# A change to a kernel

A Trainium2 kernel in raw Bass. Each change is traced through the code before it is run; then its result is given, and at the end why.

## The inputs

From the reference program:

~~~python
D_MODEL = 1024
BATCH = 1
SEQ = 2048
DEPTH = 1
HEAD_DIM = 64
ATTN_WIDTH = D_MODEL // 2
N_HEADS = ATTN_WIDTH // HEAD_DIM
N_KV_HEADS = 2
KV_GROUP = N_HEADS // N_KV_HEADS
KV_WIDTH = N_KV_HEADS * HEAD_DIM
WINDOW = 128
ATTN_BLOCK = 128
ROPE_THETA = 10000.0
NEG_INF = -1e30
LRU_WIDTH = D_MODEL - ATTN_WIDTH
LRU_BLOCKS = 8
LRU_BLOCK_DIM = LRU_WIDTH // LRU_BLOCKS
CONV_WIDTH = 4
LRU_C = 8.0
MIX_WIDTH = ATTN_WIDTH + LRU_WIDTH
IN_WIDTH = ATTN_WIDTH + 2 * KV_WIDTH + 2 * LRU_WIDTH
N_EXPERTS = 64
TOP_K = 8
N_GROUPS = 8
TOPK_GROUPS = 4
D_EXPERT = D_MODEL // 4
ROUTED_SCALE = 2.5
MOE_BLOCK = 128
ALPHA = (2.0 * DEPTH) ** 0.25
BETA = (8.0 * DEPTH) ** -0.25
NORM_EPS = 1e-5
kernel_name = "hymba_swa_rglru_moe_deepnorm"
_drawn_inputs = setup_inputs
def setup_inputs(seed: int = 0) -> dict:
    key = jax.random.key(seed)
    ks = jax.random.split(key, 32)
    L = DEPTH
    f32 = jnp.float32
    def nrm(k, shape, scale):
        return jax.random.normal(k, shape, f32) * scale
    u = jax.random.uniform(ks[8], (L, LRU_WIDTH), f32, minval=0.9, maxval=0.999)
    s = u ** (1.0 / LRU_C)
    lam = jnp.log(s) - jnp.log1p(-s)
    return {
        "x": nrm(ks[0], (BATCH, SEQ, D_MODEL), 1.0),
        "w_in": nrm(ks[1], (L, D_MODEL, IN_WIDTH), D_MODEL ** -0.5),
        "conv_w": nrm(ks[2], (L, CONV_WIDTH, LRU_WIDTH), CONV_WIDTH ** -0.5),
        "conv_b": nrm(ks[3], (L, LRU_WIDTH), 0.02),
        "w_rg": nrm(ks[4], (L, LRU_BLOCKS, LRU_BLOCK_DIM, LRU_BLOCK_DIM), LRU_BLOCK_DIM ** -0.5),
        "b_rg": nrm(ks[5], (L, LRU_WIDTH), 0.02),
        "w_ig": nrm(ks[6], (L, LRU_BLOCKS, LRU_BLOCK_DIM, LRU_BLOCK_DIM), LRU_BLOCK_DIM ** -0.5),
        "b_ig": nrm(ks[7], (L, LRU_WIDTH), 0.02),
        "lam": lam,
        "sinks": nrm(ks[9], (L, N_HEADS), 0.5),
        "g_attn": 1.0 + nrm(ks[10], (L, ATTN_WIDTH), 0.02),
        "g_lru": 1.0 + nrm(ks[11], (L, LRU_WIDTH), 0.02),
        "w_out": nrm(ks[12], (L, MIX_WIDTH, D_MODEL), MIX_WIDTH ** -0.5 * BETA),
        "ln1_g": 1.0 + nrm(ks[13], (L, D_MODEL), 0.02),
        "ln1_b": nrm(ks[14], (L, D_MODEL), 0.02),
        "w_router": nrm(ks[15], (L, D_MODEL, N_EXPERTS), D_MODEL ** -0.5),
        "e_bias": nrm(ks[16], (L, N_EXPERTS), 0.01),
        "w_gate": nrm(ks[17], (L, N_EXPERTS, D_MODEL, D_EXPERT), D_MODEL ** -0.5),
        "w_up": nrm(ks[18], (L, N_EXPERTS, D_MODEL, D_EXPERT), D_MODEL ** -0.5),
        "w_down": nrm(ks[19], (L, N_EXPERTS, D_EXPERT, D_MODEL), D_EXPERT ** -0.5 * BETA),
        "ws_gate": nrm(ks[20], (L, D_MODEL, D_EXPERT), D_MODEL ** -0.5),
        "ws_up": nrm(ks[21], (L, D_MODEL, D_EXPERT), D_MODEL ** -0.5),
        "ws_down": nrm(ks[22], (L, D_EXPERT, D_MODEL), D_EXPERT ** -0.5 * BETA),
        "ln2_g": 1.0 + nrm(ks[23], (L, D_MODEL), 0.02),
        "ln2_b": nrm(ks[24], (L, D_MODEL), 0.02),
    }
def setup_inputs(seed=0):
    import zlib
    import numpy as np
    out = dict(_drawn_inputs(seed))
    spreads = {}
    factors = {'b_rg': 4.924, 'b_ig': 4.215, 'sinks': 4.88, 'ln2_g': 2.912, 'ln2_b': 2.849}
    for name, (base, spread) in spreads.items():
        noise = np.random.default_rng([zlib.crc32(name.encode()), seed]).standard_normal(out[name].shape)
        drawn = base * np.exp(spread * noise) if base else spread * noise
        out[name] = __import__('jax').numpy.asarray(drawn.astype(out[name].dtype))
    for name, factor in factors.items():
        out[name] = (out[name] * factor).astype(out[name].dtype)
    return out
~~~

## The kernel

This version passes the check below. Parts that the changes do not touch are left out, as marked.

~~~python
from contextlib import ExitStack
import numpy as np
import concourse.bass as bass
from concourse import mybir
P = 128
D = 1024
SEQ = 2048
TILES = SEQ // P
KC = D // P
HD = 64
HEADS = 8
KVH = 2
ATT = 512
LRU = 512
LC = LRU // P
TAPS = 4
IN_W = 1792
Q_COL, KV_COL, XR_COL, YG_COL = 0, 512, 768, 1280
GROUP = 4
GT = GROUP * P
GROUPS = TILES // GROUP
EXPERTS = 64
TOP_K = 8
EGROUPS = 8
EG_SIZE = EXPERTS // EGROUPS
TOPK_GROUPS = 4
FE = 256
ROUTED_SCALE = 2.5
BLOCKS = SEQ * TOP_K // P + EXPERTS
ROW_W = D + EXPERTS
ROWS = SEQ + P
ALPHA = 2.0 ** 0.25
EPS = 1e-5
NEG = -1e30
LRU_C = 8.0
W_SLOTS = 2
# ... lines 37 to 42 stand in the diff
WORDS = BLOCKS + AHEAD
NEXT_BIT, RANK_BIT, FIRST_BIT = 6, 12, 19
F = mybir.dt.float32
FR = mybir.dt.float32r
I32 = mybir.dt.int32
U32 = mybir.dt.uint32
ALU = mybir.AluOpType
ACT = mybir.ActivationFunctionType
AX = mybir.AxisListType
def carry_wait(eng, passed):
    eng.sem_inc(passed, 1)
class Bank:
    def __init__(self, ctx, nc, name, shape, sem):
        self.tile = ctx.enter_context(nc.psum_tensor(name, shape, F))
        self.full = sem(name + "_full")
        self.done = sem(name + "_done")
# ... lines 59 to 70 left out
def bcast(ap, axis, n):
    pairs = [list(x) for x in ap.ap]
    pairs.insert(axis, [0, n])
    return bass.AP(tensor=ap.tensor, offset=ap.offset, ap=pairs)
def wo_view(raw_gu):
    return raw_gu[:].rearrange("p s k n -> p (s k n)").rearrange("p (k n) -> p k n", n=D)
def mixed_view(raw_d, n):
    return raw_d[:, 0, n, :].rearrange("p (k n) -> p k n", k=KC)
def mixer(nc, x, w_in, conv_w, conv_b, w_rg, b_rg, w_ig, b_ig, lam, sinks, g_attn, g_lru,
          ident, ident_h, cos_h, sin_h, mask_h, maskf_h, split_d, mixed, ssa, ssl,
          w_out, raw_gu, raw_d, wo_hi, wo_lo, shared, early):
    wo_in, wohi_s, wolo_s, mixed_in = early
    spent = []
    with ExitStack() as ctx:
        def sb(name, shape, dt=F):
            return ctx.enter_context(nc.sbuf_tensor(name, shape, dt))
        def sem(name):
            spent.append(nc.alloc_semaphore(name=name))
# ... lines 89 to 101 left out
        rows = sb("rows", [(TAPS + 5) * LC, P])
# ... lines 103 to 106 left out
        sp = sb("sp", [P, 8, LC])
# ... lines 108 to 117 left out
        V = sb("V", [P, GROUP + 1, P])
# ... lines 119 to 122 left out
        mx, nm, ds, es, den, dtot, rden = (small[:, i, :] for i in range(7))
# ... lines 124 to 138 left out
        T = {name: Use(psT[k % 2]) for k, name in enumerate(names)}
# ... lines 140 to 166 left out
        def raw_pieces(b):
            c = b % LC
            if b < LC:
                return [(slice(4 * h, 4 * h + 4), raw_xr[h](slice(0, 4), c)) for h in range(2)]
            if c < 2:
                return [(slice(0, KC), raw_yg01[:, :, c * P:(c + 1) * P])]
            return [(slice(4 * h, 4 * h + 4), raw_yg23[h][:, :, (c - 2) * P:(c - 1) * P]) for h in range(2)]
# ... lines 174 to 224 left out
        def _(sp_):
# ... lines 226 to 242 left out
            def load_wo(q):
                dst = wo_view(raw_gu)[:, 2 * q:2 * q + 2, :]
                if q >= 2:
                    sp_.dma_start(dst, w_out[0, 2 * q * P:(2 * q + 2) * P, :].rearrange("(k p) n -> p k n", p=P)).then_inc(wo_in[q], 16)
                    return
                for j in range(KVH):
                    rows = w_out[0, j * ATT // KVH:(j + 1) * ATT // KVH, :].rearrange("(c d) n -> d c n", d=HD)
                    sp_.dma_start(dst[j * HD:(j + 1) * HD], rows[:, 2 * q:2 * q + 2, :]).then_inc(wo_in[q], 16)
# ... lines 251 to 258 left out
            for h, t_ in enumerate((RG, IG)):
# ... lines 260 to 314 left out
            for n in range(2):
                sp_.dma_start(mixed_view(raw_d, n), mixed[n]).then_inc(mixed_in[n], 16)
# ... lines 317 to 360 left out
        def _(act):
            with nc.allow_non_contiguous_dma("small constants"):
                act.dma_start(lamc, lam[0].rearrange("(c p) -> p c", p=P)).then_inc(ident_lam_in, 16)
                act.dma_start(rows[0:TAPS * LC, :], conv_w[0].rearrange("k (c p) -> (k c) p", p=P)).then_inc(rows_in, 16)
                for i, v in ((0, conv_b), (1, b_rg), (2, b_ig), (4, g_lru)):
                    at = (TAPS + i) * LC
                    act.dma_start(rows[at:at + LC, :], v[0].rearrange("(c p) -> c p", p=P)).then_inc(rows_in, 16)
                at = (TAPS + 3) * LC
                for j in range(KVH):
                    act.dma_start(rows[at:at + LC, j * HD:(j + 1) * HD],
# ... lines 371 to 408 left out
            def sigmoid(name, dst, bias, c, g):
# ... lines 410 to 415 left out
                nc.scalar.activation(dst[:, c, :], u.tile[:], ACT.Sigmoid, bias=bias[:, c:c + 1]).then_inc(u.bank.done, 1)
# ... lines 417 to 451 left out
            def exps(i):
                act.wait_ge(ds_s, i + 1)
                nc.scalar.activation(es, ds, ACT.Exp)
# ... lines 455 to 550 left out
            for c in range(KC):
                act.wait_ge(wo_in[c // 2], 32 if c < 4 else 16)
                nc.scalar.activation(wo_hi[:, c, :], wo_view(raw_gu)[:, c, :], ACT.Copy).then_inc(wohi_s, 1)
            square_o(TILES - 1)
        @block.vector
        def _(dve):
            def low_x(t, g):
                u = T["x", t, g]
                dve.wait_ge(xhi_s, GROUP * g + t + 1)
                at = slice(t * P, (t + 1) * P)
                nc.vector.tensor_tensor(xT[1][:, :, at], u.tile[:], xT[0][:, :, at], ALU.subtract).then_inc(u.bank.done, 1)
# ... lines 562 to 566 left out
            def low_qkv():
                for n in range(4):
                    raw, cols = (raw_q, slice(0, KV_COL)) if n < 2 else (raw_kv, slice(KV_COL, XR_COL))
                    ks = slice(4 * (n % 2), 4 * (n % 2) + 4)
# ... lines 571 to 623 left out
            def gate(c, g):
# ... lines 625 to 630 left out
            def rope_part(part, i):
# ... lines 632 to 642 left out
                last = nc.vector.tensor_tensor(r1[:, :, 1, :], v[:, :, 0, :], s1, ALU.mult)
                if part:
                    if i % GROUP == GROUP - 1:
                        nc.vector.tensor_copy(V[:, 0, :], u.tile[:, P:2 * P])
                    last = nc.vector.tensor_copy(V[:, i % GROUP + 1, :], u.tile[:, P:2 * P])
                last.then_inc(u.bank.done, 1)
# ... lines 649 to 665 left out
            def scores_max(i):
# ... lines 667 to 674 left out
                nc.vector.tensor_tensor(ds, nm, nsink[:], ALU.subtract).then_inc(ds_s, 1)
# ... lines 676 to 706 left out
            for g in range(GROUPS):
# ... lines 708 to 776 left out
                if g < GROUPS - 1:
                    for c in range(LC):
                        gate(c, g)
            scan(GROUPS - 1, range(2, LC))
            divide(TILES - 1)
            for c in range(LC):
                gate(c, GROUPS - 1)
# ... lines 784 to 788 left out
            for c in range(WO_EARLY):
                dve.wait_ge(wohi_s, c + 1)
                nc.vector.tensor_tensor(wo_lo[:, c, :], wo_view(raw_gu)[:, c, :], wo_hi[:, c, :],
# ... lines 792 to 794 left out
        def _(pe):
# ... lines 796 to 822 left out
            def qkv(i):
                t = i % GROUP
                for name, col, n, pieces in (("q", Q_COL, ATT, 2), ("kv", KV_COL, 2 * P, 4)):
# ... lines 826 to 829 left out
                    for p, (w, x_, k) in enumerate(passes):
# ... lines 831 to 921 left out
            def turn_rows():
# ... lines 923 to 926 left out
                nc.tensor.transpose(u.tile[:, 0, 0:n], rows[:], ident[0:n, 0:n]).then_inc(u.bank.full, 1)
# ... lines 928 to 964 left out
class Step:
    def __init__(self, turn, k):
        self.n, self.turn, self.slot = turn * 2 + k, turn + k // 2, k % 2
    def next(self):
        return Step(self.turn, 1) if self.slot == 0 else Step(self.turn, 2)
    def wait(self, eng, sem, behind=0, per=1, of=None):
        eng.wait_ge(sem, (self.n + 1 - behind) * per + ((of - per) if of else 0))
# ... lines 972 to 974 left out
    def wait_slot(self, eng, sems, behind=0, per=1):
        eng.wait_ge(sems[self.slot], (self.turn + 1 - behind) * per)
def nothing(s):
    pass
def two_deep(eng, steps, head, tail):
# ... lines 980 to 992 left out
    last = steps // 2 - 1
    both(Step(last, 1), Step(last, 0))
    for f in tails:
        f(Step(last, 1))
def loads_ahead(eng, steps, load, store, last_store=None):
    load(Step(0, 0))
    with eng.Fori(0, steps // 2 - 2) as i:
        for k in range(2):
            load(Step(i, k + 1))
            store(Step(i, k))
    turn = steps // 2 - 2
    load(Step(turn, 1))
    for n in range(4):
        (store if n < 2 or last_store is None else last_store)(Step(turn, n))
def output_and_route(nc, passed, x, w_out, ln1_g, ln1_b, w_router, e_bias, ident, before_h, mixed, ssa, ssl,
                     htab, hT_d, mask, cum, raw_gu, raw_d, wo_hi, wo_lo, early, prefetch, row_out, hT_out, wt_out, acc, kept_out, spent, ahead, load_consts):
    wohi_s, wolo_s, mixed_in = early[1:]
    s_hi, s_lo, psG, psA, shared_in, hi_s, lo_s, first_in, gu_s = ahead
    HALF = KC // 2
    used_up = []
    routes = [(t, 2) for t in range(0, TILES, 2)]
    with ExitStack() as ctx:
        def sb(name, shape, dt=F):
            return ctx.enter_context(nc.sbuf_tensor(name, shape, dt))
        def ps(name, shape):
            return ctx.enter_context(nc.psum_tensor(name, shape, F))
        def sem(name):
            used_up.append(nc.alloc_semaphore(name=name))
            return used_up[-1]
        wo = wo_view(raw_gu)
        wr = sb("wrouter", [P, KC, EXPERTS])
        before = sb("before", [P, EGROUPS, EGROUPS])
# ... lines 1025 to 1030 left out
        mT = [mixed_view(raw_d, i) for i in range(2)]
# ... lines 1032 to 1162 left out
        def _(act):
# ... lines 1164 to 1187 left out
            def split_high(c):
                if c == 0:
                    act.wait_ge(shared_in, 16 * 3)
                nc.scalar.activation(s_hi[:, 2 * c:2 * c + 2, :], raw_gu[:, 1, 2 * c:2 * c + 2, :], ACT.Copy).then_inc(hi_s, 1)
# ... lines 1192 to 1214 left out
        def _(dve):
# ... lines 1216 to 1257 left out
            def group_scores(r):
# ... lines 1259 to 1263 left out
                for i in range(w):
                    at = slice(i * EGROUPS, (i + 1) * EGROUPS)
                    last = nc.vector.tensor_tensor(sel[:, at, :, :], bcast(s[:, at, :], 2, 2), bcast(b, 2, 2), ALU.add)
                link(last)
                first = sel[:, 0:G, 0, :]
                partner = bass.AP(tensor=first.tensor, offset=first.offset + 1,
# ... lines 1270 to 1281 left out
            def allowed(r):
# ... lines 1283 to 1288 left out
                for i in range(w):
                    last = nc.vector.max(top[:, i, :], msel[:, i, :])
                link(last)
                for i in range(w):
                    last = nc.vector.match_replace(out=rep[:, i, :], in_to_replace=top[:, i, :], in_values=msel[:, i, :],
                                                   imm_value=4 * NEG)
                link(last)
# ... lines 1296 to 1308 left out
            def split_low(c):
                dve.wait_ge(hi_s, c + 1)
                nc.vector.tensor_tensor(s_lo[:, 2 * c:2 * c + 2, :], raw_gu[:, 1, 2 * c:2 * c + 2, :], s_hi[:, 2 * c:2 * c + 2, :],
# ... lines 1312 to 1352 left out
        def _(pe):
            passes = ((mT_hi, wo_hi), (mT_hi, wo_lo), (mT_lo, wo_hi))
            def half(n, acc, k0, hf):
                for part, (left, right) in enumerate(passes):
# ... lines 1357 to 1371 left out
            def first_tile():
                pe.wait_ge(mhi_s, 1)
                for part, (left, right) in enumerate(passes):
# ... lines 1375 to 1429 left out
def place_and_share(nc, ident, consts, place_in, mask, cum, dpf, dbf, table, n_turns, idx, xg, gi, gi_s, x_in,
                    shared_in, raw_gu, raw_d, htab, hT_d, acc, prefetch_first, prefetch_second, row_out, hT_out, wt_out, kept_out, acc_out, spent, ahead, first_weights):
    s_hi, s_lo, psG, psO, _, _, _, _, gu_s = ahead
    trif, iota, token, blockno = consts
    hT, hT_hi, hT_lo, away, split, guhi_s, gulo_s, loaded = first_weights
# ... lines 1435 to 1437 left out
    with ExitStack() as ctx:
        def sb(name, shape, dt=F):
            return ctx.enter_context(nc.sbuf_tensor(name, shape, dt))
        def ps(name, shape):
            return ctx.enter_context(nc.psum_tensor(name, shape, F))
        def sem(name):
            return ctx.enter_context(nc.semaphore(name))
# ... lines 1445 to 1472 left out
        be = sb("be", [P, 4, 2])
# ... lines 1474 to 1518 left out
        d_pieces = [(raw_d[:, 1, c, :], s_d[:, 0, c, :], s_d[:, 1, c, :]) for c in range(FE // P)]
        PIECES = len(d_pieces)
        block = ctx.enter_context(nc.Block())
        halves = (slice(0, KC // 2), slice(KC // 2, KC))
# ... lines 1523 to 1566 left out
        def _(pool):
# ... lines 1568 to 1577 left out
            for k in range(2):
                nc.gpsimd.tensor_copy(gi[k][:], idx[:, k:k + 1]).then_inc(gi_s, 1)
                pool.wait_ge(gi_s, k + 1)
                nc.gpsimd.indirect_dma_start(out=xg[k][:], out_offset=None, in_=htab,
                                             in_offset=bass.IndirectOffsetOnAxis(ap=gi[k][:, 0:1], axis=0)).then_inc(x_in[k], 16)
        @block.scalar
        def _(act):
# ... lines 1585 to 1600 left out
            def places(n):
                if compared(n):
                    act.wait_ge(away_s, n // 3 + 1)
                else:
# ... lines 1605 to 1609 left out
                    for k in range(TOP_K):
                        last = nc.scalar.activation(away[n % 2][:, k, :], iota[:, 0:P], ACT.Abs, scale=-1.0, bias=dpf[:, n, k:k + 1])
                    last.then_inc(abs_s, 1)
# ... lines 1613 to 1616 left out
                    nc.scalar.activation(OP[n % RING][:], away[n % 2][:], ACT.Relu, scale=token[:, n:n + 1]).then_inc(hotp_s, 1)
                else:
                    nc.scalar.activation(OP[n % RING][:], away[n % 2][:], ACT.Relu, scale=token[:, TILES + n:TILES + n + 1],
                                         bias=token[:, n:n + 1]).then_inc(hotp_s, 1)
            high(2)
            for k in range(2):
                act.wait_ge(wt_out[k], 16 * TILES // 4)
            silu(0)
            for raw, hi, lo in d_pieces:
                nc.scalar.activation(hi, raw, ACT.Copy).then_inc(shared_hi_s, 1)
            for n in range(EARLY):
                if n + 1 < EARLY:
                    silu(n + 1)
                high_HT(n)
                if n + 3 < EARLY:
                    high(n + 3)
# ... lines 1633 to 1640 stand in the diff
                for t in dispatched(n):
                    places(t)
                if n == EARLY - 3:
                    for t in dispatched(n + 1):
                        places(t)
        @block.vector
        def _(dve):
            done = [0]
            def link(ins):
                done[0] += 1
                ins.then_inc(seq, 1)
                dve.wait_ge(seq, done[0])
            def low(n):
                dve.wait_ge(hThi_s, n - DONE + 1)
                nc.vector.tensor_tensor(hT_lo[n % 2][:], hT[n % 2][:], hT_hi[n % 2][:], ALU.subtract).then_inc(hTlo_s, 1)
            def product(n):
# ... lines 1657 to 1683 left out
            def positions():
# ... lines 1685 to 1688 left out
                for n in range(TILES):
                    last = nc.vector.max(d8[:, n, :], dm[:, n, :])
                link(last)
# ... lines 1692 to 1729 left out
            def codes():
# ... lines 1731 to 1733 left out
                at = be[:, 0, :]
                for q, bit in ((1, RANK_BIT), (2, NEXT_BIT)):
                    link(nc.vector.scalar_tensor_tensor(out=be[:, 0, :], in0=be[:, q, :], scalar=float(1 << bit), in1=at,
                                                        op0=ALU.mult, op1=ALU.add))
                nc.vector.scalar_tensor_tensor(out=code[:], in0=be[:, 3, :], scalar=float(1 << FIRST_BIT), in1=at,
# ... lines 1739 to 1746 left out
            def split_low(pieces, first):
                for n, (raw, hi, lo) in enumerate(pieces):
# ... lines 1749 to 1770 left out
            for n in range(EARLY):
# ... lines 1772 to 1780 left out
                if n == EARLY - 2:
                    indices()
                    dve.wait_ge(guhi_s, 1)
                    nc.vector.tensor_tensor(split[:, 1, halves[0], :], raw_gu[:, 0, halves[0], :], split[:, 0, halves[0], :],
# ... lines 1785 to 1798 left out
        def _(pe):
            pe.wait_ge(cast_s, 3)
            nc.tensor.matmul(psC[:, 0:EXPERTS], ones[:], cumb[:, TILES, :], start=True, stop=True).then_inc(count_s, 1)
            def row_ranks():
                pe.wait_ge(tri_s, 1)
                for hf in range(2):
                    t8 = slice(hf * 8, hf * 8 + 8)
# ... lines 1806 to 1839 left out
            def down(n):
# ... lines 1841 to 1846 left out
                for hf in range(2):
                    for part, (left, right) in enumerate(((HT_hi, 0), (HT_hi, 1), (HT_lo, 0))):
# ... lines 1849 to 1856 left out
                for j in range(2):
                    nc.tensor.matmul(psC[0:1, j * P:(j + 1) * P], code[:, j:j + 1], ident[:], start=True, stop=True).then_inc(row_s, 1)
            row_ranks()
            turn_H(0)
            gate_up(2, (0, 1, 2))
            down(0)
            for n in range(1, EARLY):
                turn_H(n)
                if n + 2 < EARLY:
                    gate_up(n + 2, (0,))
                    down(n)
                    gate_up(n + 2, (1, 2))
                for t in dispatched(n):
                    dispatch(t)
                if n == EARLY - 2:
                    nc.tensor.matmul(psD[:, 0:BLOCKS], zr[:, 0:P], zr[:], start=False, stop=True, skip_group_check=True).then_inc(disp_s, 1)
# ... lines 1873 to 1881 stand in the diff
        def sb(name, shape, dt=F):
            return ctx.enter_context(nc.sbuf_tensor(name, shape, dt))
        def ps(name, shape):
            return ctx.enter_context(nc.psum_tensor(name, shape, F))
        def sem(name):
            return ctx.enter_context(nc.semaphore(name))
        HALF = KC // 2
        gu_hi, gu_lo = gu[:, :, 0], gu[:, :, 1]
        sb("gap5", [P, 112])
        d_hi = sb("d_hi", [P, 2, FE // P, D], FR)
        d_lo = sb("d_lo", [P, 2, FE // P, D], FR)
        xT_hi = [sb(f"xT_hi{i}", [P, KC, P], FR) for i in range(2)]
        xT_lo = [sb(f"xT_lo{i}", [P, KC, P], FR) for i in range(2)]
        sg = sb("sg5", [P, FE])
        H = [sb(f"H5_{i}", [P, FE]) for i in range(2)]
        HT_hi = sb("HT_hi", [P, FE // P, P], FR)
# ... lines 1898 to 1903 left out
        gate_in, up_in, down_in = loaded
# ... lines 1905 to 1920 left out
        def load(eng, ap, high):
            _, v = nc.values_load_multi_w_load_instructions(
                ap, engines=[eng.engine], min_val=0, max_val=high,
                skip_runtime_bounds_check_because="the tables hold block counts and expert numbers clamped on the chip")
# ... lines 1925 to 1927 left out
        class Entry:
            def __init__(self, word):
                self.word = word
            def expert(self):
# ... lines 1932 to 1936 left out
            def slot(self):
# ... lines 1938 to 1940 left out
        def entries(eng, first, n):
            ap = table[0:1, first:first + n] if isinstance(first, int) else table[0:1, bass.ds(first, n)]
            return [Entry(v) for v in load(eng, ap, (1 << FIRST_BIT + 1) - 1)]
        GU_SPLITS = 2
        def parts(raw, slot):
            def piece(t, at, k):
                return t[:, bass.ds(at, 1) if not isinstance(at, int) else slice(at, at + 1), k, :].rearrange("p a k n -> p (a k) n")
            for t, hi, lo, k in ((wgu, gu_hi, gu_lo, slice(0, HALF)), (wgu, gu_hi, gu_lo, slice(HALF, KC)),
                                 (wd, d_hi, d_lo, slice(0, FE // P))):
                yield piece(t, raw, k), piece(hi, slot, k), piece(lo, slot, k)
        def when_first(eng, entry, body):
            with eng.If(entry.first() > 0):
                body()
            with eng.Else():
                eng.sem_inc(passed, 1)
        def steps(i):
            for n in range(TURN):
                s = Step(i * (TURN // 2) + n // 2, n % 2)
                yield n, s, n % 2
        def turns(eng, body):
            nt = eng.value_load(n_turns[0:1, 0:1], min_val=0, max_val=BLOCKS // TURN)
            with eng.Fori(0, BLOCKS // TURN // BUNCH) as j:
                with eng.If(j * BUNCH < nt):
                    with eng.Fori(0, BUNCH) as q:
                        i = j * BUNCH + q
                        with eng.If(i < nt):
                            body(i)
                        with eng.Else():
                            eng.sem_inc(passed, 1)
                with eng.Else():
                    eng.sem_inc(passed, 1)
            return nt
        @block.sync
        def _(sp):
            with sp.Fori(0, EXPERTS // W_SLOTS - 1) as i:
# ... lines 1976 to 1981 stand in the diff
                            sp.wait_ge(dlo_s, before)
# ... lines 1983 to 1991 stand in the diff
                carry_wait(sp, passed)
# ... lines 1993 to 2000 stand in the diff
                nc.gpsimd.tensor_copy(gi[slot][:], idx[:, bass.ds(b, 1)] if not isinstance(b, int) else idx[:, b:b + 1]).then_inc(gi_s, 1)
                pool.wait_ge(gi_s, nth)
                carry_wait(pool, passed)
                nc.gpsimd.indirect_dma_start(out=xg[slot][:], out_offset=None, in_=htab,
                                             in_offset=bass.IndirectOffsetOnAxis(ap=gi[slot][:, 0:1], axis=0)).then_inc(x_in[slot], 16)
            for b in range(2, AHEAD):
                pool.wait_ge(turned[1], b - 1)
                pool.wait_ge(pairw_s, b - 1)
                gather(b, b % 2, b + 1)
            for k in range(2):
                pool.wait_ge(acc_out[k], 16 * EARLY // 2)
            def body(i):
                for n, s, k in steps(i):
                    pool.wait_ge(turned[1], s.n + 3)
                    pool.wait_ge(pairw_s, s.n + 3)
                    carry_wait(pool, passed)
                    gather(s.n + AHEAD, k, s.n + AHEAD + 1)
                    nc.gpsimd.tensor_copy(si[k][:], idx[:, bass.ds(s.n, 1)]).then_inc(si_s, 1)
# ... lines 2019 to 2021 left out
                    pool.wait_ge(added[1 - k], (s.turn + k) * 16)
                    carry_wait(pool, passed)
                    nc.gpsimd.indirect_dma_start(out=acc, out_offset=bass.IndirectOffsetOnAxis(ap=si[k][:, 0:1], axis=0),
                                                 in_=y[k][:], in_offset=None, compute_op=ALU.add).then_inc(added[k], 16)
            nt = turns(pool, body)
            for k in range(2):
                pool.wait_ge(x_in[k], nt * (16 * TURN // 2) + 16 * AHEAD // 2)
            carry_wait(pool, passed)
        @block.scalar
        def _(act):
            def evac_x(nth, slot):
                for h in range(2):
                    act.wait_ge(turned[h], nth)
                    nc.scalar.activation(xT_hi[slot][:, h * HALF:(h + 1) * HALF, :], psX[h][:], ACT.Copy).then_inc(xhi_s[h], 1)
            def high(src, dst, done):
# ... lines 2037 to 2056 stand in the diff
                    high(src, hi, dhi_s)
            def silu(nth, slot, products):
                act.wait_ge(gu_s, nth)
                if products is not None:
                    act.wait_ge(H_s, products)
                nc.scalar.activation(sg[:], psG[slot][:, 0:FE], ACT.Silu).then_inc(silu_s, 1)
            high(*pieces[2][0:2], dhi_s)
            when_first(act, block0, lambda: split_gate_up(block0, None))
            silu(1, 0, None)
            evac_x(2, 1)
            when_first(act, block0, lambda: split_down(block0, None))
            when_first(act, block1, lambda: split_gate_up(block1, 1))
            def body(i):
                nexts = entries(act, i * TURN + 1, TURN + 1)
                for n, s, k in steps(i):
                    s.wait(act, HTps_s)
# ... lines 2073 to 2082 left out
        def _(dve):
            def evac_x(h, nth, slot):
                dve.wait_ge(xhi_s[h], nth)
                at = slice(h * HALF, (h + 1) * HALF)
                nc.vector.tensor_tensor(xT_lo[slot][:, at, :], psX[h][:], xT_hi[slot][:, at, :], ALU.subtract).then_inc(xlo_s[h], 1)
            def low(n, src, hi, dst):
                nc.vector.tensor_tensor(dst, src, hi, ALU.subtract).then_inc(dlo_s if n == 2 else gulo_s, 1)
            block0, block1 = entries(dve, 0, 2)
            pieces = list(parts(0, 1))
            def split_first(n):
                dve.wait_ge(*((dhi_s, 1) if n == 2 else (guhi_s, n + 1)))
                carry_wait(dve, passed)
                low(n, *pieces[n])
            def split(entry, n):
                raw = within(entry.next() & 1, 0, 1)
                src, hi, lo = list(parts(raw, 1 - entry.slot()))[n]
# ... lines 2099 to 2102 left out
                carry_wait(dve, passed)
                low(n, src, hi, lo)
            def pair_weight(entry, slot, gathered):
                dve.wait_ge(x_in[slot], gathered * 16)
                carry_wait(dve, passed)
                nc.vector.tensor_copy(pairw[slot][:], xg[slot][:, bass.ds(entry.expert() + D, 1)]).then_inc(pairw_s, 1)
            def product(nth, slot):
# ... lines 2110 to 2113 left out
                nc.vector.scalar_tensor_tensor(out=H[slot][:], in0=psG[slot][:, FE:2 * FE], scalar=pairw[slot][:],
# ... lines 2115 to 2148 left out
        def _(pe):
            def turn_x(slot, half):
                for c in range(HALF):
                    m = nc.tensor.transpose(psX[half][:, c, :], xg[slot][:, (half * HALF + c) * P:(half * HALF + c + 1) * P], ident[:])
                m.then_inc(turned[half], 1)
            def gate_up_high(nth, slot, entry):
# ... lines 2155 to 2159 left out
                w = entry.slot()
                carry_wait(pe, passed)
                for n, right in enumerate((gu_hi, gu_lo)):
                    for c in range(KC):
                        nc.tensor.matmul(psG[slot][:], xT_hi[slot][:, c, :],
                                         right[:, bass.ds(w, 1), c, :].rearrange("p a n -> p (a n)"),
                                         start=(n == 0 and c == 0), stop=False)
            def gate_up_low(nth, slot, entry):
                for h in range(2):
                    pe.wait_ge(xlo_s[h], nth)
                w = entry.slot()
                carry_wait(pe, passed)
                for c in range(KC):
                    m = nc.tensor.matmul(psG[slot][:], xT_lo[slot][:, c, :],
                                         gu_hi[:, bass.ds(w, 1), c, :].rearrange("p a n -> p (a n)"),
                                         start=False, stop=(c == KC - 1))
                m.then_inc(gu_s, 1)
            def turn_H(slot):
                for c in range(2):
                    m = nc.tensor.transpose(psH[:, c * P:(c + 1) * P], H[slot][:, c * P:(c + 1) * P], ident[:])
# ... lines 2180 to 2196 left out
            def body(i):
                words = entries(pe, i * TURN, TURN + 2)
                for n, s, k in steps(i):
                    w, r = words[n].slot(), words[n].rank()
# ... lines 2201 to 2204 left out
                    carry_wait(pe, passed)
                    s.wait(pe, HThi_s)
                    carry_wait(pe, passed)
                    for h in range(2):
                        for part, (left, right) in enumerate(((HT_hi, d_hi), (HT_hi, d_lo), (HT_lo, d_hi))):
                            if h == 0 and part == 2:
                                s.wait(pe, HTlo_s)
                                carry_wait(pe, passed)
                            for c in range(2):
                                m = nc.tensor.matmul(psY[:, h, :], left[:, c, :],
                                                     right[:, bass.ds(w, 1), c, h * 512:(h + 1) * 512].rearrange("p a n -> p (a n)"),
# ... lines 2216 to 2220 left out
                    carry_wait(pe, passed)
                    turn_H(1 - k)
                    pe.wait_ge(x_in[1 - k], (s.turn + k + 2) * 16 )
                    carry_wait(pe, passed)
# ... lines 2225 to 2229 left out
def late_view(raw_gu, raw_d, i):
    if i < 4:
        return raw_gu[:, 1, 2 * i:2 * i + 2, :].rearrange("p a b -> p (a b)").rearrange("p (k n) -> p k n", k=KC)
    return raw_d[:, 1, i - 4, :].rearrange("p (k n) -> p k n", k=KC)
def share_and_norm(nc, passed, ident, ln2_g, ln2_b, hT_d, acc, out, raw_gu, raw_d, shared_in, hT_in, n_turns, added):
    LATE = TILES - EARLY
    with ExitStack() as ctx:
        def sb(name, shape, dt=F):
            return ctx.enter_context(nc.sbuf_tensor(name, shape, dt))
        def ps(name, shape):
            return ctx.enter_context(nc.psum_tensor(name, shape, F))
        def sem(name):
            return ctx.enter_context(nc.semaphore(name))
        s_gu = sb("s_gu6", [P, 2, KC, 2 * FE], FR)
        s_d = sb("s_d6", [P, 2, FE // P, D], FR)
        hT = [late_view(raw_gu, raw_d, i) for i in range(HT_AHEAD)]
# ... lines 2246 to 2298 left out
        gu_pieces = [(raw_gu[:, 0, 2 * c:2 * c + 2, :], s_gu[:, 0, 2 * c:2 * c + 2, :], s_gu[:, 1, 2 * c:2 * c + 2, :]) for c in range(KC // 2)]
        d_pieces = [(raw_d[:, 0, c, :], s_d[:, 0, c, :], s_d[:, 1, c, :]) for c in range(FE // P)]
# ... lines 2301 to 2316 left out
        def _(sp):
# ... lines 2318 to 2329 left out
            for k in range(2):
                sp.wait_ge(added[k], nt * (16 * TURN // 2))
                carry_wait(sp, passed)
# ... lines 2333 to 2344 left out
        def _(pool):
# ... lines 2346 to 2355 left out
            def at(t):
                return slice(t, t + 1)
            def factors(t):
                link(nc.gpsimd.tensor_tensor(rstd[:, at(t)], ve[:, at(t)], nhalf[:], ALU.pow))
                nc.gpsimd.tensor_tensor(nmr[:, at(t)], nmean[:, at(t)], rstd[:, at(t)], ALU.mult).then_inc(factor_s, 1)
            def own_factors(t):
                pool.wait_ge(stat_s, 3 * own.index(t) + 3)
                nc.gpsimd.tensor_scalar(nmean[:, at(t)], mv[:, t, 0:1], -1.0, None, ALU.mult)
                link(nc.gpsimd.tensor_scalar(ve[:, at(t)], mv[:, t, 1:2], EPS, None, ALU.add))
                factors(t)
            def mean(t):
                pool.wait_ge(total_s, other.index(t) + 1)
                nc.gpsimd.tensor_scalar(nmean[:, at(t)], total[:, at(t)], -1.0 / D, None, ALU.mult).then_inc(nmean_s, 1)
            def other_factors(t):
                pool.wait_ge(square_s, other.index(t) + 1)
                pool.wait_ge(nmean_s, other.index(t) + 1)
                link(nc.gpsimd.tensor_scalar(ve[:, at(t)], square[:, at(t)], 1.0 / D, EPS, ALU.mult, ALU.add))
                factors(t)
            def last_factor(t):
                pool.wait_ge(stat_s, 3 * own.index(t) + 3)
                link(nc.gpsimd.tensor_scalar(ve[:, at(t)], mv[:, t, 1:2], EPS, None, ALU.add))
                nc.gpsimd.tensor_tensor(rstd[:, at(t)], ve[:, at(t)], nhalf[:], ALU.pow).then_inc(last_s, 1)
# ... lines 2378 to 2453 left out
        def _(dve):
            def split_low(pieces, first):
                for n, (raw, hi, lo) in enumerate(pieces):
# ... lines 2457 to 2534 left out
        def _(pe):
# ... lines 2536 to 2563 left out
            def down(n):
# ... lines 2565 to 2570 left out
                for hf in range(2):
                    for part, (left, right) in enumerate(((HT_hi, 0), (HT_hi, 1), (HT_lo, 0))):
# ... lines 2573 to 2581 left out
            for n in range(EARLY, TILES):
# ... lines 2583 to 2585 left out
                down(n)
                if n + 2 < TILES:
                    gate_up(n + 2, (1, 2))
def decoder_layer(nc, x, w_in, conv_w, conv_b, w_rg, b_rg, w_ig, b_ig, lam, sinks, g_attn, g_lru, w_out,
                  ln1_g, ln1_b, w_router, e_bias, w_gate, w_up, w_down, ws_gate, ws_up, ws_down, ln2_g, ln2_b,
# ... lines 2591 to 2596 left out
    with ExitStack() as ctx:
        def sb(name, shape, dt=F):
            return ctx.enter_context(nc.sbuf_tensor(name, shape, dt))
# ... lines 2600 to 2605 left out
        passed = ctx.enter_context(nc.semaphore("passed"))
        with ExitStack() as under:
            def sbu(name, shape, dt, side):
                return under.enter_context(nc.sbuf_tensor(name, shape, dt, side=side))
            wqkv_hi = sbu("wqkv_hi", [P, KC, XR_COL], FR, "left")
            IG = sbu("IG", [P, LC, GT], F, "left")
            wring = [sbu(f"wring{i}", [P, 2, KC, P], FR, "left") for i in range(2)]
            sbu("gap_right", [P, 96], F, "right")
            A = sbu("A", [P, LC, GT], F, "right")
            wqkv_lo = sbu("wqkv_lo", [P, KC, XR_COL], FR, "right")
            xT = [sbu(f"xT_{n}", [P, KC, GT], FR, "right") for n in ("hi", "lo")]
        shared = ([wqkv_hi, wqkv_lo], wring, xT, IG, A)
        with ExitStack() as under:
            raw_gu_lo = sbu("raw_gu_lo", [P, W_SLOTS, KC, 2 * FE], FR, "left")
        raw_gu = sb("raw_gu", [P, W_SLOTS, KC, 2 * FE])
        raw_d = sb("raw_d", [P, W_SLOTS, FE // P, D])
        early = ([ctx.enter_context(nc.semaphore(f"wo_in{i}")) for i in range(KC // 2)],
                 ctx.enter_context(nc.semaphore("wohi_s")), ctx.enter_context(nc.semaphore("wolo_s")),
                 [ctx.enter_context(nc.semaphore(f"mixed_in{i}")) for i in range(2)])
        out_weights = ExitStack()
        out_weights.enter_context(nc.sbuf_tensor("gap_wo", [P, 96], F, side="right"))
        wo_hi, wo_lo = (out_weights.enter_context(nc.sbuf_tensor(n, [P, KC, D], FR, side="right")) for n in ("wo_hi", "wo_lo"))
# ... lines 2628 to 2634 stand in the diff
        added = [ctx.enter_context(nc.semaphore(f"added{i}")) for i in range(2)]
        row_out = [ctx.enter_context(nc.semaphore(f"row_out{i}")) for i in range(2)]
        hT_out = [ctx.enter_context(nc.semaphore(f"hT_out{i}")) for i in range(2)]
        wt_out = [ctx.enter_context(nc.semaphore(f"wt_out{i}")) for i in range(2)]
        shared_hi_s = ctx.enter_context(nc.semaphore("ahead_hi_s"))
        shared_lo_s = ctx.enter_context(nc.semaphore("ahead_lo_s"))
        first_in = [ctx.enter_context(nc.semaphore(f"first_in{i}")) for i in range(2)]
        shared_gu_s = ctx.enter_context(nc.semaphore("shared_gu_s"))
        def prefetch_shared(eng):
            load_expert(eng, *(w.unsqueeze(1) for w in (ws_gate, ws_up, ws_down)), 0, 1, raw_gu, raw_d, [shared_in] * 3)
        def prefetch_shared_again(eng):
            load_expert(eng, *(w.unsqueeze(1) for w in (ws_gate, ws_up, ws_down)), 0, 0, raw_gu, raw_d, [shared_in] * 3)
        def prefetch_hT(eng):
# ... lines 2648 to 2658 stand in the diff
            def sbr(name, shape):
                return routing.enter_context(nc.sbuf_tensor(name, shape, F))
            s_hi = routing.enter_context(nc.sbuf_tensor("s_hi", [P, KC, 2 * FE], FR))
            mask = sbr("mask", [P, TILES, EXPERTS])
            cum = sbr("cum", [P, TILES + 1, EXPERTS])
            dpf = sbr("dpf", [P, TILES, TOP_K])
            dbf = sbr("dbf", [P, TILES, TOP_K])
            consts = (sbr("trif", [P, P]), sbr("iota", [P, BLOCKS]), sbr("token", [P, 2 * TILES]), sbr("blockno", [P, 2]))
            psG0 = routing.enter_context(nc.psum_tensor("psG0", [P, 2 * FE], F))
            psO = routing.enter_context(nc.psum_tensor("psO", [P, 2, 512], F))
            ahead = (s_hi, raw_gu_lo[:, 1], [psG0[:], psO[:, 0, :]], psO, shared_in, shared_hi_s, shared_lo_s, first_in, shared_gu_s)
            def load_consts(eng):
                trif, iota, token, blockno = consts
                eng.dma_start(trif[:], tri_h[:, 0, :]).then_inc(place_in, 16)
                eng.dma_start(iota[:], bcast(iota_h, 0, P)).then_inc(place_in, 16)
                with nc.allow_non_contiguous_dma("small constants"):
                    eng.dma_start(token[:], token_h).then_inc(place_in, 16)
                    eng.dma_start(blockno[:], blockno_h).then_inc(place_in, 16)
            spent = output_and_route(nc, passed, x, w_out, ln1_g, ln1_b, w_router, e_bias, ident, before_h, mixed,
                             ssa[:], ssl[:], htab, hT_d, mask, cum, raw_gu, raw_d, wo_hi, wo_lo, early, prefetch_shared,
                             row_out, hT_out, wt_out, acc, kept_out, spent, ahead, load_consts)
# ... lines 2680 to 2682 left out
            gathered.enter_context(nc.sbuf_tensor("gap_gu", [P, 80], F, side="right"))
            gi_s = gathered.enter_context(nc.semaphore("gi_s"))
            x_in = [gathered.enter_context(nc.semaphore(f"xg_in{i}")) for i in range(2)]
# ... lines 2686 to 2693 left out
            first_split.enter_context(nc.sbuf_tensor("held_half", [P, 2, KC, 2 * FE], FR, side="right"))
            guhi_s = gathered.enter_context(nc.semaphore("guhi_s"))
            gulo_s = gathered.enter_context(nc.semaphore("gulo_s"))
            acc_out = [gathered.enter_context(nc.semaphore(f"acc_out{i}")) for i in range(2)]
            place_and_share(nc, ident, consts, place_in, mask, cum, dpf, dbf, table, n_turns, idx, xg, gi, gi_s, x_in,
                            shared_in, raw_gu, raw_d, htab, hT_d, acc, prefetch_first, prefetch_second, row_out, hT_out, wt_out, kept_out, acc_out, spent, ahead,
                            (hT4, hT4_hi, hT4_lo, away4, gu[:, 1], guhi_s, gulo_s, loaded))
        first_split.close()
        gathered.enter_context(nc.sbuf_tensor("held_whole", [P, 2, 2, KC, 2 * FE], FR, side="right"))
        y = [sb(f"y5_{i}", [P, D]) for i in range(2)]
        si = [sb(f"si{i}", [P, 1], I32) for i in range(2)]
        experts(nc, passed, w_gate, w_up, w_down, ident, htab, acc, table, n_turns, idx, xg, gi, gi_s, x_in, acc_out, gu, guhi_s, gulo_s, raw_gu, raw_d,
                loaded, y, si, added,
                prefetch_shared_again, prefetch_hT)
        gathered.close()
        share_and_norm(nc, passed, ident, ln2_g, ln2_b, hT_d, acc, out, raw_gu, raw_d, shared_in, hT_in, n_turns, added)
# ... lines 2710 to 2729 left out
_INS = ["x", "w_in", "conv_w", "conv_b", "w_rg", "b_rg", "w_ig", "b_ig", "lam", "sinks", "g_attn", "g_lru", "w_out",
        "ln1_g", "ln1_b", "w_router", "e_bias", "w_gate", "w_up", "w_down", "ws_gate", "ws_up", "ws_down",
        "ln2_g", "ln2_b"]
_OUTS = [((1, SEQ, D), "float32")]
def kernel(**inputs):
# ... lines 2735 to 2741 left out
    for name in _INS + list(consts):
        a = _np.ascontiguousarray(inputs[name] if name in inputs else consts[name])
        arrays[f"in_{name}_dram"] = a
        args.append(nc.dram_tensor(f"in_{name}_dram", a.shape, _mybir.dt.from_np(a.dtype), kind="ExternalInput").ap())
    for i, (shape, dtype) in enumerate(_OUTS):
        dt = _mybir.dt.from_np(_np.dtype(dtype))
        args.append(nc.dram_tensor(f"out_{i}_dram", shape, dt, kind="ExternalOutput").ap())
# ... lines 2749 to 2752 left out
~~~

## The check

Each version is built for the chip and then run in the instruction-level simulator with its race detector on. The run must end, and the outputs must be finite and agree with the reference within bounds. A version can fail by a data race, a semaphore race, a deadlock, NaN or inf, wrong values, a read of memory that it has not written, or a refusal by the build. The simulator fills memory that was never written with NaN and refuses most reads of bytes that still belong to an earlier tile. The race detector takes semaphore waits and drains, with what follows from them, as order. Queue order serves between TensorE's matmuls and transposes, except in the row-tile case below; on another engine it does not order a compute instruction's write after an earlier compute instruction's read, whatever the distance. It also counts as data races, when nothing orders them, two engines on one PSUM bank and 32-partition quadrant, reads included; two matmuls from different row tiles of one tiling mode into one bank and quadrant; and two Pool instructions in which different Q7 cores both read or both write the same 16 partitions, the cores being counted from each operand's start partition. A wait on an engine's compute instruction covers its earlier compute instructions. Most reads of SBUF or PSUM bytes last written under another tensor's name are refused, padding included.

## Change 1, to the kernel above

~~~diff
--- before.py
+++ after.py
@@ -37,6 +37,7 @@
 AHEAD = 4
 EARLY = 8
 HT_AHEAD = 6
+GU_PARTS, D_PARTS = 4, 2
 TURN = 2
 BUNCH = 8
 WO_EARLY = 2
@@ -1633,8 +1634,9 @@
                 if n == EARLY - 2:
                     act.wait_ge(gu_s, EARLY)
                     act.wait_ge(disp_s, TILES)
-                    act.wait_ge(loaded[0], 16)
-                    act.wait_ge(loaded[1], 16)
+                    for w in range(2):
+                        for p in range(2):
+                            act.wait_ge(loaded[w][p], 16 * GU_PARTS // 2)
                     for at in halves:
                         nc.scalar.activation(split[:, 0, at, :], raw_gu[:, 0, at, :], ACT.Copy).then_inc(guhi_s, 1)
                     continue
@@ -1873,9 +1875,21 @@
                     table_row()
                 if n + 2 >= EARLY:
                     down(n)
-def load_expert(eng, w_gate, w_up, w_down, expert, slot, wgu, wd, loaded):
-    for w, sm, dst in zip((w_gate, w_up, w_down), loaded, (wgu[:, slot, :, 0:FE], wgu[:, slot, :, FE:], wd[:, slot])):
-        eng.dma_start(dst, w[0, expert].rearrange("(k p) n -> p k n", p=P)).then_inc(sm, 16)
+def weight_parts(w, dst, down, by_run=False):
+    n = D_PARTS if down else GU_PARTS
+    each = (FE // P if down else KC) // n
+    rows = w.rearrange("a (p k) n -> p (a k) n" if by_run and not down else "a (k p) n -> p (a k) n", p=P)
+    for q in range(n):
+        at = slice(q * each, (q + 1) * each)
+        yield dst[:, at, :], rows[:, at, :]
+def load_expert(eng, w_gate, w_up, w_down, expert, slot, wgu, wd, loaded, in_parts=False):
+    gate, up = wgu[:, slot, :, 0:FE], wgu[:, slot, :, FE:]
+    for w, sm, dst in zip((w_gate, w_up, w_down), loaded, (gate, up, wd[:, slot])):
+        if in_parts:
+            for q, (to, rows) in enumerate(weight_parts(w[0, expert:expert + 1], dst, w is w_down, by_run=False)):
+                eng.dma_start(to, rows).then_inc(sm[q % 2], 16)
+        else:
+            eng.dma_start(dst, w[0, expert].rearrange("(k p) n -> p k n", p=P)).then_inc(sm, 16)
 def experts(nc, passed, w_gate, w_up, w_down, ident, htab, acc, table, n_turns, idx, xg, gi, gi_s, x_in, acc_out, gu, guhi_s, gulo_s, wgu, wd, loaded, y, si, added,
             prefetch_shared, prefetch_hT):
     with ExitStack() as ctx:
@@ -1976,6 +1990,7 @@
                 for s in range(W_SLOTS):
                     e = i * W_SLOTS + W_SLOTS + s
                     before = sp.value_load(table[0:1, bass.ds(e + WORDS, 1)], min_val=0, max_val=EXPERTS)
+                    ahead = [(down_in, D_PARTS, e - 1, q) for q in range(D_PARTS - 2, D_PARTS)]
                     for w, sm, dst in ((w_gate, gate_in, wgu[:, s, :, 0:FE]), (w_up, up_in, wgu[:, s, :, FE:]),
                                        (w_down, down_in, wd[:, s])):
                         if sm is down_in:
@@ -1983,9 +1998,13 @@
                         else:
                             sp.wait_ge(gulo_s, 2 * before)
                         carry_wait(sp, passed)
-                        sp.wait_ge(sm, e * 16)
-                        carry_wait(sp, passed)
-                        sp.dma_start(dst, w[0, bass.ds(e, 1)].rearrange("a (k p) n -> p (a k) n", p=P)).then_inc(sm, 16)
+                        n = D_PARTS if sm is down_in else GU_PARTS
+                        for q, (to, rows) in enumerate(weight_parts(w[0, bass.ds(e, 1)], dst, sm is down_in, by_run=False)):
+                            last, of, load, part = ahead.pop(0)
+                            sp.wait_ge(last[q % 2], load * (16 * of // 2) + 16 * (part // 2 + 1))
+                            carry_wait(sp, passed)
+                            sp.dma_start(to, rows).then_inc(sm[q % 2], 16)
+                            ahead.append((sm, n, e, q))
             for s, prefetch in enumerate((prefetch_shared, prefetch_hT)):
                 before = sp.value_load(table[0:1, WORDS + EXPERTS + s:WORDS + EXPERTS + s + 1], min_val=0, max_val=EXPERTS)
                 sp.wait_ge(dlo_s, before)
@@ -1993,8 +2012,9 @@
                 sp.wait_ge(gulo_s, 2 * before)
                 carry_wait(sp, passed)
                 prefetch(sp)
-            for sm in (gate_in, up_in, down_in):
-                sp.wait_ge(sm, 16 * EXPERTS)
+            for sm, parts_ in ((gate_in, GU_PARTS), (up_in, GU_PARTS), (down_in, D_PARTS)):
+                for p in range(2):
+                    sp.wait_ge(sm[p], 16 * parts_ // 2 * EXPERTS)
         @block.gpsimd
         def _(pool):
             def gather(b, slot, nth):
@@ -2037,20 +2057,23 @@
                 carry_wait(act, passed)
                 nc.scalar.activation(dst, src, ACT.Copy).then_inc(done, 1)
             block0, block1 = entries(act, 0, 2)
-            act.wait_ge(down_in, 16)
+            for p in range(2):
+                act.wait_ge(down_in[p], 16 * D_PARTS // 2)
             pieces = list(parts(0, 1))
             evac_x(1, 0)
             def split_gate_up(entry, before):
                 e = entry.next()
-                act.wait_ge(gate_in, e * 16 + 16)
-                act.wait_ge(up_in, e * 16 + 16)
+                for p in range(2):
+                    act.wait_ge(gate_in[p], (e + 1) * (16 * GU_PARTS // 2))
+                    act.wait_ge(up_in[p], (e + 1) * (16 * GU_PARTS // 2))
                 if before is not None:
                     act.wait_ge(gu_s, before)
                 for src, hi, lo in list(parts(within(e & 1, 0, 1), 1 - entry.slot()))[0:2]:
                     high(src, hi, guhi_s)
             def split_down(entry, before):
                 e = entry.next()
-                act.wait_ge(down_in, e * 16 + 16)
+                for p in range(2):
+                    act.wait_ge(down_in[p], (e + 1) * (16 * D_PARTS // 2))
                 if before is not None:
                     act.wait_ge(yps_s[1], before)
                 for src, hi, lo in list(parts(within(e & 1, 0, 1), 1 - entry.slot()))[2:]:
@@ -2628,7 +2651,7 @@
         spent = mixer(nc, x, w_in, conv_w, conv_b, w_rg, b_rg, w_ig, b_ig, lam, sinks, g_attn, g_lru,
               ident, ident_h, cos_h, sin_h, mask_h, maskf_h, split_d, mixed, ssa, ssl,
               w_out, raw_gu, raw_d, wo_hi, wo_lo, shared, early)
-        loaded = [ctx.enter_context(nc.semaphore(n)) for n in ("gate_in", "up_in", "down_in")]
+        loaded = [[ctx.enter_context(nc.semaphore(f"{n}{p}")) for p in range(2)] for n in ("gate_in", "up_in", "down_in")]
         shared_in = ctx.enter_context(nc.semaphore("shared_in"))
         hT_in = [ctx.enter_context(nc.semaphore(f"hT6_in{i}")) for i in range(HT_AHEAD)]
         kept_out = [ctx.enter_context(nc.semaphore(f"kept_out{i}")) for i in range(2)]
@@ -2648,11 +2671,12 @@
             for i in range(HT_AHEAD):
                 eng.dma_start(late_view(raw_gu, raw_d, i), hT_d[EARLY + i]).then_inc(hT_in[i], 16)
         def prefetch_first(eng):
-            load_expert(eng, w_gate, w_up, w_down, 0, 0, raw_gu, raw_d, loaded)
+            load_expert(eng, w_gate, w_up, w_down, 0, 0, raw_gu, raw_d, loaded, in_parts=True)
         def prefetch_second(eng):
-            for sm in loaded:
-                eng.wait_ge(sm, 16)
-            load_expert(eng, w_gate, w_up, w_down, 1, 1, raw_gu, raw_d, loaded)
+            for sm, n in zip(loaded, (GU_PARTS, GU_PARTS, D_PARTS)):
+                for p in range(2):
+                    eng.wait_ge(sm[p], 16 * n // 2)
+            load_expert(eng, w_gate, w_up, w_down, 1, 1, raw_gu, raw_d, loaded, in_parts=True)
         place_in = ctx.enter_context(nc.semaphore("place_in"))
         gathered = ExitStack()
         with ExitStack() as routing:
~~~

### Trace

1. Hunks in order.
- Constants: `GU_PARTS, D_PARTS = 4, 2`.
- The ScalarE wait at `n == EARLY - 2`: `loaded[w][p]` against 32 replaces `loaded[0]` and `loaded[1]` against 16.
- `weight_parts` and `load_expert(..., in_parts)`: gate and up are cut in four pieces each, down in two, and piece q raises `sm[q % 2]` by 16.
- Sync loop in `experts`: the wait `sp.wait_ge(sm, e * 16)` goes, and a list `ahead` supplies one wait per piece.
- Closing waits on the sync queue: both semaphores of each weight.
- ScalarE waits in `experts`: thresholds of 32 per load for gate and up, 16 for down.
- `loaded`: three semaphores become six.
- `prefetch_first` and `prefetch_second`: in parts, the second behind waits on the first.

2. Shapes. Gate has KC = 8 chunks, so `each` = 2 and the pieces are chunks 0:2, 2:4, 4:6 and 6:8. Down has FE // P = 2 chunks, `each` = 1. `w[0, expert:expert + 1]` is [1, 1024, 256], and `"a (k p) n -> p (a k) n"` gives [128, 8, 256]. A piece is [128, 2, 256], equal to `dst[:, at, :]`. With `by_run=False` the layout is the old one. In the dynamic loop `w[0, bass.ds(e, 1)]` has the same form as before. The down source is 256 rows, giving [128, 2, 1024], also matching. `w is w_down` compares the loop variable with the argument, before any slicing, so it selects correctly. Shapes and placement agree.

3. Counts per load. gate_in0 receives q = 0 and q = 2, which is 32; gate_in1 receives q = 1 and 3, also 32. up_in behaves alike. down_in0 and down_in1 receive 16 each. The consumers wait for `(e + 1) * 32` and `(e + 1) * 16`. The closing waits are 32 * 64 = 2048 and 16 * 64 = 1024, the sums over 64 experts. All thresholds are reachable, so no wait lacks increments.

4. First load. Are q = 0 and q = 2 in flight together on gate_in0 a fault by themselves? ScalarE waits for 32, and `prefetch_second` waits for 32 before issuing anything more. Within load 0 that value is reached only when both pieces are complete, and load 1 cannot add to it early. The same holds for up at 32 and down at 16, including `act.wait_ge(down_in[p], 16)` in `experts`. Load 0 is sound.

5. Load 1 in `prefetch_second`. After load 0's waits, ten pieces are issued with no wait between them. gate_in0 goes from 32 to 64 by q = 0 and q = 2; up_in0 likewise; down_in0 from 16 to 32 by one piece. No printed line waits for them in that function. Every wait on `loaded` had to change form because its elements became lists, and the diff shows none for load 1 in `place_and_share`.

6. The sync loop at i = 0, s = 0: e = 2. `ahead` is [(down_in, 2, 1, 0), (down_in, 2, 1, 1)].
- gate q = 0: down_in0 >= 1 * 16 + 16 = 32.
- gate q = 1: down_in1 >= 32.
- gate q = 2: pops gate q = 0, gate_in0 >= 2 * 32 + 16 = 80.
- gate q = 3: gate_in1 >= 80.
- up q = 0 and 1: gate_in0 and gate_in1 >= 96.
- up q = 2 and 3: up_in0 and up_in1 >= 80.
- down q = 0 and 1: up_in0 and up_in1 >= 96.
The parity of `last[q % 2]` always matches `part`, since the popped piece is two back.

7. Middle trip, e = 31. gate q = 0 waits for down_in0 >= 496, which is load 30 complete on that semaphore. gate_in0 before issue: load 30's q = 2 was waited for by up q = 0 of load 30 at 31 * 32 = 992. So in steady state a new increment on a semaphore follows a wait by the same queue for every earlier one. Last trip, e = 63: the same, with `ahead` naming load 62. The steady state closes.

8. Does that argument hold at e = 2? It relied on the previous trip's up q = 0 having waited for gate q = 2. Load 1 was not issued by this loop and has no such waits. Before the change, `sp.wait_ge(sm, e * 16)` made gate_in reach 32, all of load 1's gate, before the load of expert 2 could add to it. That line is gone. What now stands ahead of gate q = 0 of load 2 is `gulo_s >= 2 * before`, then down_in0 >= 32. The latter proves load 1's down piece complete, not its gate pieces.

9. Can the down wait cover the gate pieces, issued earlier on the same queue? The Trainium skill's page on DMA bandwidth and descriptors says completion is not FIFO per issuing engine and that nothing orders DMAs across the 16 engines. The semaphore order there is per SDMA engine. The stated check counts waits and drains as order, so issue position gives nothing.

10. Can `gulo_s` cover it? Load 2 overwrites slot 0, which held expert 0. The code that fills the `before` word is left out. The wait needed for that overwrite is the split of expert 0: its `guhi_s` increments and the first `gulo_s` one come from the `halves` lines of the earlier function, the second `gulo_s` one from `split_first(1)`, which waits for `guhi_s` only. Those follow ScalarE's wait on load 0 only. A `before` of 1 is then satisfied without any wait on load 1.

11. Who waits at the level in question? `when_first(act, block0, lambda: split_gate_up(block0, None))` with `e = entry.next()` = 1 when expert 1 holds a block. It waits gate_in0 >= 64. With load 1 at 32 + 16 from q = 0, the new gate q = 0 of load 2 can supply the other 16 while load 1's q = 2 is outstanding. Then 64 is reached with chunks 4:6 of slot 1 not yet landed. That wait can be met by different increments. gate_in1 has the same defect through q = 1, and up_in can have it through up q = 0 and 1 of load 2, which wait on gate_in only.

12. Is the issue of load 2 perhaps ordered after ScalarE's wait at 64? Nothing printed from ScalarE's split of expert 1 flows back to the sync queue before gate q = 0. The first such wait would be `gulo_s` for e = 3. So both orders are possible. From 80 onward the sync queue's own wait accounts for all pieces of loads 1 and 2, so the fault is limited to the start.

13. Remaining places. `prefetch_shared_again` keeps `in_parts=False` with `[shared_in] * 3`, plain semaphores, so it is legal. No load's destination changes; overwrites of slot 0 and slot 1 keep their `gulo_s` and `dlo_s` waits. For e = 3, gate over slot 1 comes after the waits at 80 and 96 on load 2, which cover load 1. No SBUF is added. Three more semaphores are taken; the total cannot be formed from the printed lines.

14. Weighing. The steady state, the counts and the shapes hold. The seam between load 1, issued without tracking, and load 2, whose `ahead` list looks only at the down pieces, leaves gate_in and up_in increments of two loads unordered around the wait for 64. A data race on slot 1 would be its consequence, but the semaphore ambiguity is met first. The forecast is a semaphore race; the uncertainty is the unseen `before` word and how finely the detector treats DMAs of one queue.

Verdict before the run: it fails with a semaphore race (chance of passing: 27 in 100).

### Result

The version passed the check. It also gave the right result on a Trainium2 chip.

## Why change 1 passed

A near version failed with a semaphore race:

~~~text
SemaphoreRace: SP (I-8262) waits for semaphore $174 down_in >= 48, which can be met by SP (I-7202) (incremented it to 48) and also by SP (I-7203) (incremented it to 64): on hardware the wait may pass after either.
~~~

From that version to this one (the hunks that bear on the fault; 5 others are left out):

~~~diff
--- before.py
+++ after.py
@@ -1886,6 +1887,6 @@
     for w, sm, dst in zip((w_gate, w_up, w_down), loaded, (gate, up, wd[:, slot])):
         if in_parts:
-            for to, rows in weight_parts(w[0, expert:expert + 1], dst, w is w_down, by_run=False):
-                eng.dma_start(to, rows).then_inc(sm, 16)
+            for q, (to, rows) in enumerate(weight_parts(w[0, expert:expert + 1], dst, w is w_down, by_run=False)):
+                eng.dma_start(to, rows).then_inc(sm[q % 2], 16)
         else:
             eng.dma_start(dst, w[0, expert].rearrange("(k p) n -> p k n", p=P)).then_inc(sm, 16)
@@ -1990,5 +1991,5 @@
                     e = i * W_SLOTS + W_SLOTS + s
                     before = sp.value_load(table[0:1, bass.ds(e + WORDS, 1)], min_val=0, max_val=EXPERTS)
-                    ahead = (down_in, D_PARTS, e, 0)
+                    ahead = [(down_in, D_PARTS, e - 1, q) for q in range(D_PARTS - 2, D_PARTS)]
                     for w, sm, dst in ((w_gate, gate_in, wgu[:, s, :, 0:FE]), (w_up, up_in, wgu[:, s, :, FE:]),
                                        (w_down, down_in, wd[:, s])):
@@ -2000,9 +2001,9 @@
                         n = D_PARTS if sm is down_in else GU_PARTS
                         for q, (to, rows) in enumerate(weight_parts(w[0, bass.ds(e, 1)], dst, sm is down_in, by_run=False)):
-                            last, of, loads, part = ahead
-                            sp.wait_ge(last, loads * (16 * of) + 16 * (part - 1))
+                            last, of, load, part = ahead.pop(0)
+                            sp.wait_ge(last[q % 2], load * (16 * of // 2) + 16 * (part // 2 + 1))
                             carry_wait(sp, passed)
-                            sp.dma_start(to, rows).then_inc(sm, 16)
-                            ahead = (sm, n, e, q + 1)
+                            sp.dma_start(to, rows).then_inc(sm[q % 2], 16)
+                            ahead.append((sm, n, e, q))
             for s, prefetch in enumerate((prefetch_shared, prefetch_hT)):
                 before = sp.value_load(table[0:1, WORDS + EXPERTS + s:WORDS + EXPERTS + s + 1], min_val=0, max_val=EXPERTS)
@@ -2647,5 +2652,5 @@
               ident, ident_h, cos_h, sin_h, mask_h, maskf_h, split_d, mixed, ssa, ssl,
               w_out, raw_gu, raw_d, wo_hi, wo_lo, shared, early)
-        loaded = [ctx.enter_context(nc.semaphore(n)) for n in ("gate_in", "up_in", "down_in")]
+        loaded = [[ctx.enter_context(nc.semaphore(f"{n}{p}")) for p in range(2)] for n in ("gate_in", "up_in", "down_in")]
         shared_in = ctx.enter_context(nc.semaphore("shared_in"))
         hT_in = [ctx.enter_context(nc.semaphore(f"hT6_in{i}")) for i in range(HT_AHEAD)]
~~~

The weak place is the seam at e = 2. Load 1 issues ten pieces with no wait between them, and the sync loop first waits on down pieces only.

The near version had one `down_in`. Load 0 left it at 32, and load 1's two down pieces took it to 48 and 64. Its tuple `(down_in, D_PARTS, e, 0)` gave 2 * 32 - 16 = 48, a midpoint with both pieces in flight, which is the threshold in the message; I-7202 and I-7203 are likely those pieces. The Trainium skill's DMA page warns of this mix of increments.

Here `then_inc(sm[q % 2], 16)` puts one load-1 down piece on each semaphore, so `down_in0 >= 32` is a full count.

The deciding rule is that page's: each engine's increment is a strongly ordered write, landing after all earlier writes from that engine. All these pieces span 128 partitions, so by the page's rule each uses all 16 engines. Down q = 0 reaching its full count therefore means load 1's earlier gate and up data and increments have landed. gate_in0 stands at 64 before load 2 can add to it. Afterwards `ahead.pop(0)` waits for the piece two back. The checker likely agrees. The reported chip run was also right.

The trace in hindsight. Step 9 went wrong: "issue position gives nothing". It took the page's "not FIFO" without its condition. The page's counterexample is a later k = 1 DMA against an earlier k = 16 one; here the slowest dim of every piece is 128 on both sides, so k = 16. The same passage gives the strongly ordered increment.

Step 8's "not its gate pieces", step 11 and step 12's "fault" at the start fall with it. Step 11 let load 2's gate q = 0 supply the last 16 of 64, but that piece is issued only after `down_in0 >= 32`, when gate_in0 already holds 64. Up is covered by the same wait. Step 12 was right that nothing printed orders load 2 after ScalarE's wait at 64, but that order was not needed. Step 14's unordered gate_in and up_in increments, its forecast semaphore race and its slot 1 data race are absent from the passing version for the same reason. Step 6 computed the decisive threshold of 32 correctly, and step 8 rightly read it as load 1's down piece complete; what was missed is what that completion says of the pieces issued before it.

To carry over. When a load is split into pieces sharing a semaphore, check whether each wait is a full count of everything in flight on it, or whether each increment it does not count is ordered after the wait or after the increments it counted. Before denying that a later piece's full count covers earlier ones, check whether both are on the same queue and use the same 16 SDMA engines.
